# A change to a kernel

A Trainium2 kernel in Tile. Each change is traced through the code before it is run; then its result is given, and at the end why.

## The inputs

From the reference program:

~~~python
D_MODEL = 1024
BATCH = 1
SEQ = 256
DEPTH = 2
CTX_LEN = 256
GRID_W = 64
ATT_HEADS = 8
ATT_KV_HEADS = 2
ATT_GROUP = ATT_HEADS // ATT_KV_HEADS
ATT_HEAD_DIM = 64
WINDOW = 128
ATT_BLOCK = 128
BAND_SIDE = WINDOW // ATT_BLOCK
ROPE_BASE = 10000.0
ML_HEADS = 4
ML_DK = 64
ML_DV = 128
ML_CONV_W = 3
HG_HEADS = 4
HG_DK = 64
HG_DV = 128
CHUNK = 64
D_FF = ((8 * D_MODEL // 3 + 127) // 128) * 128
N_BRANCH = 3
N_SUB = 3
N_MOD = 3 * N_SUB
EPS = 1e-6
ATT_Q = ATT_HEADS * ATT_HEAD_DIM
ATT_KV = ATT_KV_HEADS * ATT_HEAD_DIM
ML_QK = ML_HEADS * ML_DK
ML_V = ML_HEADS * ML_DV
HG_K = HG_HEADS * HG_DK
HG_V = HG_HEADS * HG_DV
COLUMN_SIZES = (ATT_Q, ATT_KV, ATT_KV,
                ML_QK, ML_QK, ML_V, ML_V, 2 * ML_HEADS, 2 * ML_HEADS,
                HG_K, HG_K, HG_K, HG_V, HG_V,
                N_BRANCH * D_MODEL)
D_IN = sum(COLUMN_SIZES)
kernel_name = "hybrid_swa_mlstm_hgrn2_diffusion_block"
_drawn_inputs = setup_inputs
def setup_inputs(seed: int = 0) -> dict:
    key = jax.random.key(seed)
    ks = jax.random.split(key, 24)
    f32 = jnp.float32
    def nrm(k, shape, scale):
        return jax.random.normal(k, shape, f32) * scale
    return {
        "x": nrm(ks[0], (BATCH, SEQ, D_MODEL), 1.0),
        "c": nrm(ks[1], (BATCH, D_MODEL), 1.0),
        "ctx": nrm(ks[2], (BATCH, CTX_LEN, D_MODEL), 1.0),
        "c_ctx": nrm(ks[3], (D_MODEL,), 1.0),
        "w_ada": nrm(ks[4], (DEPTH, D_MODEL, N_MOD * D_MODEL), 0.5 * D_MODEL ** -0.5),
        "b_ada": nrm(ks[5], (DEPTH, N_MOD * D_MODEL), 0.02),
        "norm_pre": 1.0 + nrm(ks[6], (DEPTH, N_SUB, D_MODEL), 0.02),
        "norm_post": 1.0 + nrm(ks[7], (DEPTH, N_SUB, D_MODEL), 0.02),
        "ffn_w1": nrm(ks[8], (DEPTH, 2, D_MODEL, D_FF), D_MODEL ** -0.5),
        "ffn_w3": nrm(ks[9], (DEPTH, 2, D_MODEL, D_FF), D_MODEL ** -0.5),
        "ffn_w2": nrm(ks[10], (DEPTH, 2, D_FF, D_MODEL), D_FF ** -0.5),
        "w_in": nrm(ks[11], (DEPTH, D_MODEL, D_IN), D_MODEL ** -0.5),
        "att_sink": nrm(ks[12], (DEPTH, ATT_HEADS), 0.5),
        "ml_conv": nrm(ks[13], (DEPTH, ML_CONV_W, 2 * ML_QK), ML_CONV_W ** -0.5),
        "ml_f_bias": jnp.linspace(3.0, 6.0, ML_HEADS, dtype=f32) + nrm(ks[14], (DEPTH, 2, ML_HEADS), 0.1),
        "ml_norm": 1.0 + nrm(ks[15], (DEPTH, ML_V), 0.02),
        "hg_lb_logits": nrm(ks[16], (DEPTH, HG_K), 0.1),
        "hg_norm": 1.0 + nrm(ks[17], (DEPTH, HG_V), 0.02),
        "w_branch_att": nrm(ks[18], (DEPTH, ATT_Q, D_MODEL), ATT_Q ** -0.5),
        "w_branch_ml": nrm(ks[19], (DEPTH, ML_V, D_MODEL), ML_V ** -0.5),
        "w_branch_hg": nrm(ks[20], (DEPTH, HG_V, D_MODEL), HG_V ** -0.5),
        "w_out": nrm(ks[21], (DEPTH, D_MODEL, D_MODEL), D_MODEL ** -0.5),
    }
def setup_inputs(seed=0):
    import zlib
    import numpy as np
    out = dict(_drawn_inputs(seed))
    spreads = {}
    factors = {'norm_pre': 3.966,
     'norm_post': 5.436,
     'att_sink': 8.0,
     'ml_norm': 8.0,
     'hg_lb_logits': 8.0,
     'hg_norm': 8.0}
    for name, (base, spread) in spreads.items():
        noise = np.random.default_rng([zlib.crc32(name.encode()), seed]).standard_normal(out[name].shape)
        drawn = base * np.exp(spread * noise) if base else spread * noise
        out[name] = __import__('jax').numpy.asarray(drawn.astype(out[name].dtype))
    for name, factor in factors.items():
        out[name] = (out[name] * factor).astype(out[name].dtype)
    return out
~~~

## The kernel

This version passes the check below. Parts that the changes do not touch are left out, as marked.

~~~python
from contextlib import ExitStack, nullcontext
import numpy as np
import concourse.bacc as bacc
import concourse.bass as bass
import concourse.tile as tile
from concourse import mybir
from concourse.bass_utils import run_bass_kernel_spmd
F32 = mybir.dt.float32
F32R = mybir.dt.float32r
I32 = mybir.dt.int32
U8 = mybir.dt.uint8
AF = mybir.ActivationFunctionType
ALU = mybir.AluOpType
AX = mybir.AxisListType
PSUM = bass.MemoryType.PSUM
D = 1024
KD = 8
LX = 256
LC = 256
T = LC + LX
DFF = 2816
KF = DFF // 128
DEPTH = 2
EPS = 1e-6
GRID_W = 64
ROPE_BASE = 10000.0
OFF_AQ, OFF_AK, OFF_MQ, OFF_MV, OFF_MO = 0, 512, 768, 1280, 1792
OFF_GATE, OFF_HQ, OFF_HF, OFF_HI, OFF_HG, OFF_BR = 2304, 2320, 2576, 3088, 3600, 4112
C_ID, C_SEL, C_M = 0, 128, 130
NCONST = 386
R_MLN, R_HGN, R_CONV = 0, 8, 16
XS = (256, 512, 0)
CS = (0, 256, 1)
NSLAB = 30
NCAR = 17
NRAW, NHI = 3, 4
ACC, BX, MX = 3, 2, 3
FIN = ((16, 8), (16, 0), (16, 0), (0, 0))
MIXB = ((0, 8), (0, 0))
PU = 2
def consts():
    cf = np.zeros((128, NCONST), np.float32)
    i = np.arange(128)
    cf[:, C_ID:C_ID + 128] = np.eye(128)
    cf[:, C_M:C_M + 128] = np.where(i[None, :] <= i[:, None], 0.0, -1e30)
    cf[:, C_M + 128:C_M + 256] = np.where(i[None, :] >= i[:, None], 0.0, -1e30)
    for s in range(2):
        cf[:, C_SEL + s] = (i % 32 == s)
    rows = LX // GRID_W
    row = np.repeat(np.arange(rows, dtype=np.float32), GRID_W)
    col = np.tile(np.arange(GRID_W, dtype=np.float32), rows)
    inv = (np.float32(ROPE_BASE) ** (-np.arange(16, dtype=np.float32) / np.float32(16))).astype(np.float32)
    dp = i % 64
    pos = np.where((dp < 32)[:, None], row[None, :], col[None, :]).astype(np.float32)
    ang = (pos * inv[dp % 16][:, None]).astype(np.float32)
    sgn = np.where(dp % 32 < 16, -1.0, 1.0)[:, None]
    cos = np.cos(ang.astype(np.float64)).astype(np.float32)
    sin = (np.sin(ang.astype(np.float64)) * sgn).astype(np.float32)
    rope = np.stack([cos * np.float32(0.125), sin * np.float32(0.125), cos, sin], axis=1).astype(np.float32)
    lv = np.zeros((128, 7, 128), np.float32)
    for n in range(7):
        h = 1 << n
        lv[:, n, :] = (i[:, None] // (2 * h) == i[None, :] // (2 * h)) & (i[:, None] // h != i[None, :] // h)
    return cf, lv, rope
def body(tc, I, out, dbg=None):
    nc = tc.nc
    with tc.tile_pool(name="cst", bufs=1) as cst, \
            tc.tile_pool(name="slab", bufs=NSLAB) as slabp, \
            tc.tile_pool(name="tmp", bufs=4) as tmpp, \
            tc.tile_pool(name="sm", bufs=8) as smp, \
            tc.tile_pool(name="stg", bufs=3) as stg, \
            tc.tile_pool(name="acc", bufs=ACC, space=PSUM) as accp, \
            tc.tile_pool(name="bx", bufs=BX, space=PSUM) as bxp, \
            tc.tile_pool(name="mx", bufs=MX, space=PSUM) as mxp:
        cnt = [0]
        def nm(p):
            cnt[0] += 1
            return f"{p}{cnt[0]}"
        def slab(dt=F32, shape=(128, 2, 512)):
            return slabp.tile(list(shape), dt, name=nm("s"), tag="s")
        def tmp(shape=(128, 512)):
            return tmpp.tile(list(shape), F32, name=nm("t"), tag="t")
        def tmb(shape=(128, 512)):
            return tmpp.tile(list(shape), F32, name=nm("u"), tag="u")
        def small(shape, dt=F32):
            return smp.tile(list(shape), dt, name=nm("m"), tag="m")
        def acc(shape=(128, 512)):
            return accp.tile(list(shape), F32, name=nm("a"), tag="a")
        def bx(shape=(128, 512)):
            return bxp.tile(list(shape), F32, name=nm("b"), tag="b")
        def mx(shape=(128, 512)):
            return mxp.tile(list(shape), F32, name=nm("x"), tag="x")
        def four():
            n = min(ACC, 4)
            return [acc() for _ in range(n)] + [bx() for _ in range(4 - n)]
        def mark(label):
            if dbg is not None:
                dbg.append((label, nc.cur_bb.bb.instructions[-1].name))
        def cap(t, p0, np_, base, dims):
            v = t[p0:p0 + np_]
            return bass.AP(v.tensor, v.offset + base, [list(v.ap[0])] + [list(d) for d in dims])
        mm = nc.tensor.matmul
        V = nc.vector
        S = nc.scalar
        G = nc.gpsimd
        cf = cst.tile([128, C_M], F32, name="cf")
        nc.sync.dma_start(cf, I["cf"][:, 0:C_M])
        idr = cst.tile([128, 128], F32R, name="idr")
        idr2 = cst.tile([128, 64], F32R, name="idr2")
        mkr = cst.tile([128, 2, 128], F32R, name="mkr")
        lvm = cst.tile([128, 7, 128], U8, name="lvm")
        ident = cf[:, C_ID:C_ID + 128]
        ones = cst.tile([128, 1], F32, name="ones")
        V.memset(ones, 1.0)
        one1 = ones[:, 0:1]
        XT = cst.tile([128, KD, T], F32, name="XT")
        mods = [cst.tile([128, 72, 2], F32, name=f"mod{l}") for l in range(DEPTH)]
        nsink = cst.tile([128, DEPTH, 8], F32, name="nsink")
        fbias = cst.tile([128, DEPTH], F32, name="fbias")
        sc = cst.tile([128, KD, 32], F32, name="sc")
        lbc = cst.tile([128, 2, 2], F32, name="lbc")
        par = {}
        def rows(parts, dma):
            t = tmp((128, 128))
            for r0, n, src in parts:
                dma(t[r0:r0 + n], src)
            return t
        def rows_to_cols(parts, n, name, dma):
            return cols(rows(parts, dma), n, name)
        def cols(t, n, name):
            ps = mx((128, n))
            nc.tensor.transpose(ps, t[:n, :], ident[:n, :n])
            c = cst.tile([128, n], F32, name=name)
            V.tensor_copy(c, ps)
            return c
# ... lines 136 to 175 left out
        def load_tokens():
            tiles = []
            for src in (I["ctx"][0, 0:128], I["ctx"][0, 128:256], I["x"][0, 0:128], I["x"][0, 128:256]):
                t = slab(shape=(128, 1024))
                nc.sync.dma_start(t, src)
                tiles.append(t)
            return tiles
        def token_columns(b, t, ssq):
            S.activation(squares, t, AF.Square, accum_out=ssq[:, b:b + 1])
            for q in range(2):
                ps = (bx if q else acc)()
                for i in range(4):
                    nc.tensor.transpose(ps[:, 128 * i:128 * i + 128], t[:, 512 * q + 128 * i:512 * q + 128 * i + 128], ident)
                V.tensor_copy(XT[:, 4 * q:4 * q + 4, 128 * b:128 * b + 128], ps.rearrange("p (i t) -> p i t", i=4))
        def raw_load(src, nk, t=None):
            if t is None:
                t = stg.tile([128, 4, 256], F32, name=nm("raw"), tag="raw", bufs=NRAW)
            nc.sync.dma_start(t[:, :nk], src.rearrange("(k p) c -> p k c", p=128))
            return t
        def unit_load(src, nk):
            return [(raw_load(src[128 * b:128 * min(b + 4, nk)], min(4, nk - b)), min(4, nk - b)) for b in range(0, nk, 4)]
        def unit_split(raws, hold=False, eng=None):
            res = []
            for raw, n in raws:
                if hold:
                    hi, lo = slab(F32R, (128, 4, 256)), slab(F32R, (128, 4, 256))
                else:
                    hi = stg.tile([128, 4, 256], F32R, name=nm("wh"), tag="wh", bufs=NHI)
                    lo = stg.tile([128, 4, 256], F32R, name=nm("wl"), tag="wl", bufs=NHI)
                S.copy(hi[:, :n], raw[:, :n])
                (eng or V).tensor_tensor(lo[:, :n], raw[:, :n], hi[:, :n].bitcast(F32), op=ALU.subtract)
                res += [(hi[:, i], lo[:, i]) for i in range(n)]
            return res
        def unit(src, nk, hold=False, eng=None):
            res = []
            for b in range(0, nk, 4):
                n = min(4, nk - b)
                res += unit_split(unit_load(src[128 * b:128 * (b + n)], n), hold, eng)
            return res
        def mm3(ps, w, c0, h, a, b, first, last):
            n = len(w)
            for i in range(n):
                hi, lo = w[i]
# ... lines 219 to 222 left out
            return end.ins
        def mod_load(l, u, own):
            return [raw_load(I["w_ada"][l, 512 * i:512 * i + 512, 256 * u:256 * u + 256], 4,
                             slab(shape=(128, 4, 256)) if own else None) for i in range(2)]
        late = []
        def settle():
            while late:
                late.pop(0)()
        def mod_mm(l, u, raw, copy, defer=False):
            bank = mx()
            ps = bank[:, 0:256]
            for k in range(KD):
                j = 32 * (k % 4)
                mm(ps[j:j + 32, :], sc[:, k, :], raw[k // 4][:, k % 4, :], start=k < 4, stop=k >= 4, tile_position=(0, j))
            sb = tmp((128, 256))
            copy(sb, ps)
            def rest():
                p2 = bank[:, 256:260].rearrange("p (i s) -> p i s", i=2)
                for i in range(2):
                    mm(p2[:, i, :], sb[:, 128 * i:128 * i + 128], cf[:, C_SEL:C_SEL + 2], start=True, stop=True)
                V.tensor_tensor(mods[l][:, 2 * u:2 * u + 2, :], p2, par[f"b{l}"][:, 2 * u:2 * u + 2, None].to_broadcast([128, 2, 2]),
                                op=ALU.add)
            if defer:
                late.append(rest)
            else:
                rest()
        batch = []
        def mod_acc(l, u, raw):
            if len(batch) % 2 == 0:
                pair = slab()
            else:
                pair = batch[-1][2]
            batch.append((l, u, pair))
            for s in range(2):
                t = pair[:, (len(batch) - 1) % 2, 256 * s:256 * s + 256]
                for k in range(KD):
                    w, c = raw[k // 4][:, k % 4, :], sc[:, k, s:s + 1]
                    if k == 0:
                        V.tensor_scalar(t, w, c, None, op0=ALU.mult)
                    else:
                        V.scalar_tensor_tensor(t, w, c, t, op0=ALU.mult, op1=ALU.add)
            if len(batch) < 4:
                return
            items = batch[:]
            batch.clear()
            def sums():
                bank = mx()
                for j in range(4):
                    mm(bank[32 * j:32 * j + 32, :], one1.to_broadcast([128, 32]), items[j][2][:, j % 2, :], start=True, stop=True,
                       tile_position=(0, 32 * j))
                sb = tmp()
                S.copy(sb, bank)
                def rest():
                    p2 = mx((128, 2, 2, 128))
                    for s in range(2):
                        for i in range(2):
                            nc.tensor.transpose(p2[:, s, i, :], sb[:, 256 * s + 128 * i:256 * s + 128 * i + 128], ident)
                    for j, (l, u, _) in enumerate(items):
                        V.tensor_tensor(mods[l][:, 2 * u:2 * u + 2, :], p2[:, :, :, 32 * j].rearrange("p s i -> p i s"),
                                        par[f"b{l}"][:, 2 * u:2 * u + 2, None].to_broadcast([128, 2, 2]), op=ALU.add)
                late.append(rest)
            late.append(sums)
        def gvec(name, r0, n):
            return par[name][:, r0:r0 + n, None].to_broadcast([128, n, 2])
        def pre_cols(l, j, d0, n):
            settle()
            A = small((128, n, 2))
            V.scalar_tensor_tensor(A, mods[l][:, 24 * j + 8 + d0:24 * j + 8 + d0 + n, :], 1.0, gvec("pre", 8 * (3 * l + j) + d0, n),
                                   op0=ALU.add, op1=ALU.mult)
            return A
        def post_cols(l, j, w):
            settle()
            g = small((128, 8, 2))
            V.scalar_tensor_tensor(g, mods[l][:, 24 * j + 16:24 * j + 24, :], w, gvec("post", 8 * (3 * l + j), 8),
                                   op0=ALU.mult, op1=ALU.mult)
            return g
# ... lines 299 to 314 left out
        def row_bcast(y, j0, nb, ps):
            for b in range(nb):
                mm(ps[:, 128 * b:128 * b + 128], y[:, j0 + b:j0 + b + 1].to_broadcast([128, 128]), ident, start=True, stop=True)
        def col_sums(ps, j0, sq, nb, first, last):
            for b in range(nb):
                mm(ps[:, j0 + b:j0 + b + 1], sq[:, 128 * b:128 * b + 128], one1, start=first and b == 0, stop=last and b == nb - 1)
        class Pre:
            def __init__(self, l, j):
                self.l, self.j = l, j
                self.h = [None] * KD
                self.A = None
            def scaled(self, d, A, st, r):
                lo, hi, s = st
                u = tmp((128, 256))
                V.scalar_tensor_tensor(u, XT[:, d, lo:hi], A[:, s:s + 1], r, op0=ALU.mult, op1=ALU.mult)
                return d, st, u
            def split(self, d, st, u):
                lo, hi, s = st
                if self.h[d] is None:
                    self.h[d] = slab(F32R)
                h, B = self.h[d], mods[self.l][:, 24 * self.j + d, s:s + 1]
                ia = S.activation(h[:, 0, lo:hi], u, AF.Identity, bias=B, scale=1.0)
                iv = V.scalar_tensor_tensor(h[:, 1, lo:hi], u, B, h[:, 0, lo:hi].bitcast(F32), op0=ALU.add, op1=ALU.subtract)
                self.end = ia.ins, iv.ins
            def chunk(self, d, A, st, r):
                self.split(*self.scaled(d, A, st, r))
            def run(self, st, r):
                if self.A is None:
                    self.A = pre_cols(self.l, self.j, 0, KD)
                for d in range(KD):
                    self.chunk(d, self.A[:, d, :], st, r)
        def square_sum(dst, a, b, eng):
            S.activation(dst[:, a:b], XT[:, 0, a:b], AF.Square)
            for d in range(1, KD):
                q = tmp()
                S.activation(q[:, a:b], XT[:, d, a:b], AF.Square)
                eng.tensor_tensor(dst[:, a:b], dst[:, a:b], q[:, a:b], op=ALU.add)
        post_done, post_x = [], []
        class Post:
            def __init__(self, l, j, w, streams, follow=True):
                self.next = follow
                self.mk = (l, j, w)
                self.streams = streams
                self.cs, self.sb = {}, {}
            def begin(self, y, st):
                self.y = y
                self.aY, self.aG, self.aX, self.SX = st
                a, b = self.streams[0][0], self.streams[-1][1]
                if self.next:
                    square_sum(self.SX, a, b, G)
                R = smp.tile([128, KD, 2, 3], F32, name=nm("R"), tag="R", bufs=2)
                g = post_cols(*self.mk)
                V.memset(R[:, :, :, 0:1], 1.0)
                V.tensor_copy(R[:, :, :, 2], g)
                V.tensor_tensor(R[:, :, :, 1], g, g, op=ALU.mult)
                self.R = R
            def chunk(self, d, ps, sts):
                R = self.R
                y = self.y(d)
                a, b = sts[0][0], sts[-1][1]
                def scaled():
                    for lo, hi, s in sts:
                        S.activation(y[:, lo:hi], ps[:, lo:hi], AF.Copy, scale=R[:, d, s, 2:3])
                if d < 6:
                    scaled()
                    qy = self.aY if d == 0 else tmb()
                    S.activation(qy[:, a:b], ps[:, a:b], AF.Square)
                    acc2 = [(self.aY, qy, V)]
                    if self.next:
                        qg, qx = (self.aG, self.aX) if d == 0 else (tmp(), tmb())
                        for lo, hi, s in sts:
                            S.activation(qg[:, lo:hi], ps[:, lo:hi], AF.Square, scale=R[:, d, s, 2:3])
                        V.tensor_tensor(qx[:, a:b], XT[:, d, a:b], y[:, a:b], op=ALU.mult)
                        acc2 += [(self.aG, qg, G), (self.aX, qx, G)]
                    if d:
                        for acc_, q, e in acc2:
                            e.tensor_tensor(acc_[:, a:b], acc_[:, a:b], q[:, a:b], op=ALU.add)
                    return
                for lo, hi, s in sts:
                    qy = tmp((128, 256))
                    ia = S.activation(qy, ps[:, lo:hi], AF.Square)
                    if self.next:
                        qx = tmb((128, 256))
                        iv = V.tensor_tensor(qx, ps[:, lo:hi], XT[:, d, lo:hi], op=ALU.mult)
                        if d == 7:
                            post_done[:] = ia.ins, iv.ins
                    nq = 2 if self.next else 1
                    cs = self.cs[s]
                    for t in range(2):
                        tk = slice(128 * t, 128 * t + 128)
                        end = d == 7 and t == 1
                        mm(cs[:, t, 0:nq], qy[:, tk], R[:, d, s, 0:nq], start=False, stop=end and not self.next)
                        if self.next:
                            mm(cs[:, t, 2:3], qx[:, tk], R[:, d, s, 2:3], start=False, stop=end)
                scaled()
            def presum(self, sts):
                for lo, hi, s in sts:
                    cs = self.cs[s] = mx((128, 2, 4))
                    if not self.next:
                        for t in range(2):
                            mm(cs[:, t, 0:1], self.aY[:, lo + 128 * t:lo + 128 * t + 128], one1, start=t == 0, stop=False)
                        continue
                    rows = mx((128, 256))
                    for j, q in enumerate((self.aY, self.aG, self.aX, self.SX)):
                        mm(rows[32 * j:32 * j + 32, :], one1.to_broadcast([128, 32]), q[:, lo:hi], start=True, stop=True,
                           tile_position=(0, 32 * j))
                    sb = tmp((128, 256))
                    S.copy(sb, rows)
                    self.sb[s] = sb
            def presum2(self, sts):
                for _, _, s in sts:
                    for t in range(2 if self.next else 0):
                        mm(self.cs[s][:, t, :], self.sb[s][:, 128 * t:128 * t + 128], cap(cf, 0, 128, C_ID, [[32, 4]]), start=t == 0,
                           stop=False)
            def steps(self, st, pre):
                lo, hi, s = st
                y1 = rsqrt_cols(self.cs[s][:, :, 0], 2, 1.0 / D)
                t, m = small((128, 2, 4)), small((128, 2))
                V.tensor_scalar(t, self.cs[s], 1.0 / D, None, op0=ALU.mult)
                V.tensor_scalar(t[:, :, 2], t[:, :, 2], 2.0, None, op0=ALU.mult)
                V.tensor_scalar(t[:, :, 3], t[:, :, 3], EPS, None, op0=ALU.add)
                for i, q in ((2, t[:, :, 1]), (3, m)):
                    for k in range(2):
                        V.tensor_scalar(m[:, k:k + 1], q[:, k:k + 1], y1[:, k:k + 1], t[:, k, i:i + 1], op0=ALU.mult, op1=ALU.add)
                V.tensor_scalar(m, m, EPS, None, op0=ALU.max)
                after = yield
                r = mx((128, 256))
                with tc.issue_after(after) if after is not None else nullcontext():
                    row_bcast(y1, 0, 2, r)
                y2 = rsqrt_cols(None, 2, None, m)
                after = yield
                r2 = mx((128, 256))
                with tc.issue_after(after) if after is not None else nullcontext():
                    row_bcast(y2, 0, 2, r2)
                post_x.clear()
                if pre.A is None:
                    pre.A = pre_cols(pre.l, pre.j, 0, KD)
                for d in range(KD):
                    yt = self.y(d)[:, lo:hi]
                    xt = XT[:, d, lo:hi]
                    with tc.issue_after(tail[0]) if self.mk[0] == DEPTH - 1 and st is self.streams[-1] else nullcontext():
                        V.tensor_tensor(yt, yt, r, op=ALU.mult)
                    post_x.append(G.tensor_tensor(xt, xt, yt, op=ALU.add).ins)
                    pre.chunk(d, pre.A[:, d, :], st, r2)
                yield
            def finish(self, st):
                return rsqrt_cols(self.cs[st[2]][:, :, 0], 2, 1.0 / D)
        class Pending:
            def __init__(self, gen):
                self.gen = gen
                next(gen)
                self.left = 2
            def step(self, after=None):
                if self.left:
                    self.left -= 1
                    self.gen.send(after)
        fillers = []
        ahead = []
        def preload(n):
            for _ in range(n):
                if fillers:
                    m = fillers.pop(0)
                    ahead.append((*m, mod_load(*m, True)))
        def flush(n):
            settle()
            for _ in range(n):
                if ahead:
                    mod_mm(*ahead.pop(0), S.copy)
        pend = []
        def drain(after=None):
            for p_ in pend:
                while p_.left:
                    p_.step(after)
            pend.clear()
        def passes(accs, h, sts, hook=None):
            n = len(ahead)
            for s_, (lo, hi, _) in enumerate(sts):
                flush(-(-n // len(sts)))
                for i in range(KD):
                    for j, (ps, w, c0) in enumerate(accs):
                        if hook:
                            hook(i, j)
                        end = mm3(ps[:, lo:hi], w[i:i + 1], c0, h[i:i + 1], lo, hi, i == 0, i == KD - 1)
                    if s_ == 0 and pend and i in (1, 5):
                        pend[0].step(end)
                drain(end)
        def ffn(l, f, h, post, streams, pre, first=(None, None)):
            a, b = streams[0][0], streams[-1][1]
            W1, W3, W2 = I["ffn_w1"][l, f], I["ffn_w3"][l, f], I["ffn_w2"][l, f]
            g = []
            units, hook = first
            nxt = []
            def gate(p1, p3):
                t = tmb()
                S.activation(t[:, a:b], p1[:, a:b], AF.Silu)
                V.tensor_tensor(t[:, a:b], t[:, a:b], p3[:, a:b], op=ALU.mult)
                gt = slab(F32R)
                S.copy(gt[:, 0, a:b], t[:, a:b])
                V.tensor_tensor(gt[:, 1, a:b], t[:, a:b], gt[:, 0, a:b].bitcast(F32), op=ALU.subtract)
                g.append(gt)
            for gi in range(KF // 2):
                cols = slice(256 * gi, 256 * gi + 256)
                if gi == 0:
                    if units:
                        u1, u3 = units
                    else:
                        u1, u3 = [], []
                        for b0 in range(2):
                            with ExitStack() as es:
                                if len(streams) == 1:
                                    for e in (*post_done, *([post_x[2]] if b0 else [])):
                                        es.enter_context(tc.issue_after(e))
                                for u, w, e in ((u1, W1, G if b0 == 0 else V), (u3, W3, G if b0 == 0 else V)):
                                    u += unit(w[512 * b0:512 * b0 + 512, cols], 4, eng=e if len(streams) == 1 else V)
                    ps = four()
                    passes([(ps[0], u1, 0), (ps[1], u1, 128), (ps[2], u3, 0), (ps[3], u3, 128)], h,
                           [(a, b, 0)] if hook else streams, hook)
                else:
                    with ExitStack() as es:
                        if hook and gi == 1:
                            for e in pre0.end:
                                es.enter_context(tc.issue_after(e))
                        u1 = nxt.pop(0) if nxt else unit(W1[:, cols], KD)
                    ps = [acc(), acc()]
                    for c in range(2):
                        mm3(ps[c][:, a:b], u1, 128 * c, h, a, b, True, True)
                    u3 = nxt.pop(0) if nxt else unit(W3[:, cols], KD)
                    ps += [acc(), acc()]
                    for c in range(2):
                        mm3(ps[2 + c][:, a:b], u3, 128 * c, h, a, b, True, True)
                if hook and gi == 1:
                    setup_params()
                for c in range(2):
                    gate(ps[c], ps[2 + c])
                if gi + 1 < KF // 2 and not (hook and gi == 0):
                    for W in (W1, W3):
                        nxt.append(unit(W[:, 256 * gi + 256:256 * gi + 512], KD))
                if gi + 1 == KF // 2:
                    nxt.append(unit(W2[0:1024, 0:256], 8))
                for _ in range(len(late)):
                    late.pop(0)()
                while ahead:
                    mod_acc(*ahead.pop(0))
                if gi < 9:
                    preload(min(PU, FIN[2 * l + f][0] - PU * gi))
            st = [slab(), slab()]
            ys = {}
            def ysl(d):
                if d // 2 not in ys:
                    ys[d // 2] = slab()
                return ys[d // 2][:, d % 2]
            for dg in range(4):
                cols = slice(256 * dg, 256 * dg + 256)
                if dg == 0:
                    post.begin(ysl, [st[i // 2][:, i % 2] for i in range(4)])
                if dg == 3 and pre is None:
                    xout = [slab(shape=(128, 1024)) for _ in range(2)]
                    for t in range(2):
                        for q in range(2):
                            o = (bx if q else mx)()
                            for i in range(4):
                                nc.tensor.transpose(o[:, 128 * i:128 * i + 128], XT[:, 4 * q + i, 256 + 128 * t:384 + 128 * t], ident)
                            S.copy(xout[t][:, 512 * q:512 * q + 512], o)
                if dg < 3 or len(streams) == 1:
                    ps = [acc(), acc()]
                    for k0 in range(0, KF, 8):
                        nk = min(8, KF - k0)
                        u2 = nxt.pop(0) if nxt else unit(W2[128 * k0:128 * (k0 + nk), cols], nk)
                        for c in range(2):
                            mm3(ps[c][:, a:b], u2, 128 * c, g[k0:k0 + nk], a, b, k0 == 0, k0 + nk == KF)
                            if dg == 3 and k0 == 16 and c == 0:
                                post.presum2(streams)
                        if dg == 3 and k0 == 8:
                            post.presum(streams)
                    for c in range(2):
                        post.chunk(2 * dg + c, ps[c], streams)
                    if dg == 3:
                        assert pre is None
                        y1 = post.finish(streams[0])
                        for t in range(2):
                            for q in range(2):
                                o = (bx if q else mx)()
                                for i in range(4):
                                    nc.tensor.transpose(o[:, 128 * i:128 * i + 128], ysl(4 * q + i)[:, 256 + 128 * t:384 + 128 * t], ident)
                                ot = xout[t][:, 512 * q:512 * q + 512]
                                V.scalar_tensor_tensor(ot, o, y1[:, t:t + 1], ot, op0=ALU.mult, op1=ALU.add)
                            nc.sync.dma_start(out[0, 128 * t:128 * t + 128], xout[t])
                else:
                    pss = [[acc(), acc()], [acc(), bx()]]
                    ws = [unit(W2[128 * k0:128 * min(k0 + 8, KF), cols], min(8, KF - k0)) for k0 in range(0, KF, 8)]
                    def part(si, n):
                        lo, hi, _ = streams[si]
                        ends = []
                        for c in range(2):
                            ends.append(mm3(pss[si][c][:, lo:hi], ws[n], 128 * c, g[8 * n:8 * n + len(ws[n])], lo, hi, n == 0, n == 2))
                            if n == 2 and c == 0:
                                post.presum2([streams[si]])
                        if n == 1:
                            post.presum([streams[si]])
                        return ends
                    part(0, 0)
                    part(1, 0)
                    part(0, 1)
                    part(0, 2)
                    for c in range(2):
                        post.chunk(6 + c, pss[0][c], [streams[0]])
                    p_ = Pending(post.steps(streams[0], pre))
                    ends = part(1, 1)
                    p_.step(ends[0])
                    ends = part(1, 2)
                    p_.step(ends[0])
                    for c in range(2):
                        post.chunk(6 + c, pss[1][c], [streams[1]])
                    pend.append(Pending(post.steps(streams[1], pre)))
            preload(FIN[2 * l + f][1])
        def proj(Win, col0, n, h, a, b, cb):
            for u in range(n):
                w = unit(Win[:, col0 + 256 * u:col0 + 256 * u + 256], KD)
                for c in range(2):
                    ps = acc()
                    mm3(ps[:, a:b], w, 128 * c, h, a, b, True, True)
                    cb(2 * u + c, ps)
        def proj_tok(Win, col0, h, dst):
            for u in range(2):
                w = unit(Win[:, col0 + 256 * u:col0 + 256 * u + 256], KD)
                for t in range(4):
                    ps = acc((128, 256))
                    tk = slice(128 * t, 128 * t + 128)
                    for k in range(KD):
                        hi, lo = w[k]
                        mm(ps, h[k][:, 0, tk], hi, start=k == 0, stop=False)
                        mm(ps, h[k][:, 0, tk], lo, start=False, stop=False)
                        mm(ps, h[k][:, 1, tk], hi, start=False, stop=k == KD - 1)
                    S.copy(dst[t // 2][:, t % 2, 256 * u:256 * u + 256], ps)
        def split_to(dst, src):
            S.copy(dst[0], src)
            V.tensor_tensor(dst[1], src, dst[0].bitcast(F32), op=ALU.subtract)
        def readout(O, hds, gcol, res, a, b):
            n = (b - a) // 128
            cs = mx((128, 4 * len(hds)))
            for i, hd in enumerate(hds):
                t = tmp()
                S.activation(t[:, a:b], O[i][:, a:b], AF.Square)
                col_sums(cs, n * i, t[:, a:b], n, i == 0, i == len(hds) - 1)
                S.activation(res[hd][:, a:b], O[i][:, a:b], AF.Copy, scale=par["mix"][:, gcol + hd:gcol + hd + 1])
            y = rsqrt_cols(cs[:, :n * len(hds)], n * len(hds), 1.0 / 128)
            for i, hd in enumerate(hds):
                r = mx()
                row_bcast(y, n * i, n, r[:, a:b])
                V.tensor_tensor(res[hd][:, a:b], res[hd][:, a:b], r[:, a:b], op=ALU.mult)
        class Carriers:
            def __init__(self, n):
                self.t = [slab() for _ in range(n)]
                self.f4 = list(range(n))
                self.f2 = []
            def lowest(self):
                self.low = min(getattr(self, 'low', 99), len(self.f4))
            def a4(self):
                i = self.f4.pop(0)
                self.lowest()
                return (self.t[i], i, None)
            def a2(self):
                if not self.f2:
                    i = self.f4.pop(0)
                    self.f2 += [(i, 0), (i, 1)]
                i, k = self.f2.pop(0)
                return (self.t[i][:, k], i, k)
# ... lines 682 to 690 left out
        def r32(t):
            return t.bitcast(F32R)
        def mix(l, h, post, need_c, pre):
# ... lines 694 to 698 left out
            C = Carriers(NCAR)
# ... lines 700 to 716 left out
            def cb_hq(i, ps):
                t, q = tmb(), hqs[i][0]
                S.activation(t[:, a:b], ps[:, a:b], AF.Sigmoid)
                V.scalar_tensor_tensor(q[:, a:b], ps[:, a:b], 0.125, t[:, a:b], op0=ALU.mult, op1=ALU.mult)
                for d in range(2):
                    V.tensor_tensor(QP[i][:, d, a:b], q[:, a:b], Fb[i][:, d, a:b], op=ALU.mult)
# ... lines 723 to 726 left out
            def hgrn(ci):
# ... lines 728 to 730 left out
                A, ACX = [Ah[0][0], Ah[1][0]], Ah[2][0]
# ... lines 732 to 749 left out
                for n in range(9):
# ... lines 751 to 775 left out
                    if n < 8:
# ... lines 777 to 786 left out
                        t2 = smp.tile([128, 2, nb // 2], F32, name=nm("tot"), tag=f"tot{n}", bufs=2 if n > 2 else 1) if n else tmp((128, 2, 256))
# ... lines 788 to 790 left out
                O = []
# ... lines 792 to 806 left out
            MQ, MK = MQh[0], MKh[0]
            for ci in range(2):
                mark(f"hgrn{l}")
                O = hgrn(ci)
# ... lines 811 to 833 left out
            MV = [t[0] for t in MVh]
# ... lines 835 to 861 left out
            def scans(dst, src, op1):
                V.tensor_tensor_scan(dst[0:32], o32, src[0:32], 0.0, ALU.mult, op1)
                V.tensor_tensor_scan(dst[32:64, 255::-1], o32b, src[32:64, 255::-1], 0.0, ALU.mult, op1)
                V.tensor_tensor_scan(dst[32:64, 511:255:-1], o32b, src[32:64, 511:255:-1], dst[32:64, 0:1], ALU.mult, op1)
# ... lines 866 to 877 left out
            mcol = smp.tile([128, 2, 4, 2, 4], F32, name=nm("mcol"), tag="mcol", bufs=1)
# ... lines 879 to 884 left out
            RNG = {2: ((0, 384), (0, 512)), 3: ((0, 512), (128, 512)), 0: ((0, 128), (0, 256)), 1: ((0, 256), (128, 256))}
            DIAG = {2: 0, 3: 384, 0: 0, 1: 128}
            POS = (2, 0, 1, 3)
            BKS = (2, 3) + ((0, 1) if need_c else ())
# ... lines 889 to 968 left out
            for hd in range(4):
                mark(f"mlstm{l}")
                O = mlstm(hd)
                readout([O], [hd], R_MLN + 4 * l, res_ml, a, b)
            C.free(MQh, MKh, *MVh)
            Y = [t[0] for t in Yh]
# ... lines 975 to 977 left out
                def put(i, v):
                    rs[i] = slab(F32R)
                    split_to((rs[i][:, 0, a:b], rs[i][:, 1, a:b]), v)
# ... lines 981 to 984 left out
                    def cb_gate(i, ps):
                        t = tmb()
                        S.activation(t[:, a:b], ps[:, a:b], AF.Sigmoid)
                        if silu:
                            V.tensor_tensor(t[:, a:b], t[:, a:b], ps[:, a:b], op=ALU.mult)
                        V.tensor_tensor(t[:, a:b], t[:, a:b], res[i][:, a:b], op=ALU.mult)
                        put(i, t[:, a:b])
# ... lines 992 to 994 left out
                    def cb_br(i, ps):
                        S.activation(sg[i][:, a:b], ps[:, a:b], AF.Sigmoid)
# ... lines 997 to 1016 left out
            AQ, AKK = [t[0] for t in AQh], AKh[0]
            AV = AVh[0].rearrange("p (b c) -> p b c", b=4)
# ... lines 1019 to 1049 left out
            def attention(j):
# ... lines 1051 to 1057 left out
                P = {}
# ... lines 1059 to 1092 left out
                def turn(bk, e, dst):
                    n = 4 if bk >= 2 else 2
                    pt = mx((128, n, 128))
                    for s in range(n):
                        nc.tensor.transpose(pt[:, s, :], P[bk, e][:, 128 * s:128 * s + 128], ident)
                    S.copy(dst[:, :, 128 * (bk % 2):128 * (bk % 2) + 128], pt)
                ph = {bk: scores(bk) for bk in (2, 3)}
                if need_c:
# ... lines 1101 to 1107 left out
                if need_c:
# ... lines 1109 to 1113 left out
                    C.free(ph[0])
                o = mx()
                if need_c:
                    for s in range(2):
                        for e in range(2):
                            mm(o[p0s[e], 0:256], AV[:, s, gc], PTc[e][:, s, :], start=s == 0, stop=False, tile_position=(0, 64 * e))
                for s in range(4):
                    for e in range(2):
                        mm(o[p0s[e], 256:512], AV[:, s, gc], PTx[e][:, s, :], start=s == 0 and not need_c, stop=s == 3, tile_position=(0, 64 * e))
                C.free(*pth)
                if need_c:
                    C.free(pch)
                S.copy(res_at[j][:, a:b], o[:, a:b])
            mark(f"att{l}")
            for j in range(4):
                attention(j)
            C.free(*AQh, AKh, AVh)
            mark(f"GBml{l}")
            gate_branch(1, 1, OFF_MO, False, res_ml, resm, "w_branch_ml")
            mark(f"GBat{l}")
            gate_branch(2, 0, None, False, res_at, resa, "w_branch_att")
            mark(f"wout{l}")
            sth = [C.a4(), C.a4()]
            post.begin(lambda d: Y[d // 2][:, d % 2], [sth[i // 2][0][:, i % 2] for i in range(4)])
            ws = []
            preload(MIXB[l][0])
            for dg in range(4):
                ws.append(unit(I["w_out"][l][:, 256 * dg:256 * dg + 256], KD, dg > 0 and need_c))
                if dg == 0 or not need_c:
                    pw = [acc(), acc()]
                    for c in range(2):
                        mm3(pw[c][:, a:b], ws[dg], 128 * c, yh, a, b, True, True)
                        if dg == 3:
                            (post.presum2 if c else post.presum)(streams)
                    for c in range(2):
                        post.chunk(2 * dg + c, pw[c], streams)
            ends = []
            for st in streams:
                if need_c:
                    for dg in range(1, 4):
                        pw = [acc(), acc()]
                        for c in range(2):
                            end = mm3(pw[c][:, st[0]:st[1]], ws[dg], 128 * c, yh, st[0], st[1], True, True)
                            if pend and (dg, c) in ((1, 0), (2, 1)):
                                pend[0].step(end)
                        if dg == 3:
                            post.presum([st])
                            post.presum2([st])
                        for c in range(2):
                            post.chunk(2 * dg + c, pw[c], [st])
                drain()
                pend.append(Pending(post.steps(st, pre)))
            if not need_c:
                drain()
            preload(MIXB[l][1])
        mark("setup")
        order = tc.manual_schedule(engines={mybir.EngineType.PE, mybir.EngineType.SP, mybir.EngineType.DVE, mybir.EngineType.Activation})
        order.__enter__()
        rc = rows([(0, 8, I["c"].rearrange("b (k p) -> (b k) p", p=128)), (8, 8, I["c_ctx"].rearrange("(k p) -> k p", p=128))],
                  nc.sync.dma_start)
        rb = rows([(0, 72, I["b_ada"][0].rearrange("(k p) -> k p", p=128))], nc.scalar.dma_start)
        rp = rows([(0, 48, I["norm_pre"].rearrange("l s (k p) -> (l s k) p", p=128))], nc.scalar.dma_start)
        tiles = load_tokens()
        W1, W3 = I["ffn_w1"][0, 0][:, 0:256], I["ffn_w3"][0, 0][:, 0:256]
        raws, lds, u1, u3 = [], [], [], []
        def load0(u):
            if u < 4:
                raws.append((mod_load(0, u, True), mod_load(0, 4 + u, True)))
            if u < 2:
                lds.append((unit_load(W1[512 * u:512 * u + 512], 4), unit_load(W3[512 * u:512 * u + 512], 4)))
        load0(0)
        V.memset(sc, 0.0)
        c = cols(rc, 16, "cc")
        S.activation(sc[:, :, 0:2], c.rearrange("p (s k) -> p k s", s=2), AF.Silu)
        ssq = small((128, 4))
        squares = slab(shape=(128, 1024))
        for b in range(4):
            token_columns(b, tiles[b], ssq)
            if b == 0:
                par["b0"] = cols(rb, 72, "pb0")
                par["pre"] = cols(rp, 48, "ppre")
        both = [CS, XS]
        pre = pre0 = Pre(0, 0)
        y0 = rsqrt_cols(ssq, 4, 1.0 / D)
        mark("mod0")
        def mods0(u):
            mod_mm(0, u, raws[u][0], V.tensor_copy, True)
            mod_mm(0, 4 + u, raws[u][1], V.tensor_copy, True)
            settle()
        def split0(u, i):
            (u1, u3)[i].extend(unit_split(lds[u][i], eng=V if i else G))
        def chunks(d):
            A = pre_cols(0, 0, d, 2)
# ... lines 1207 to 1216 left out
        def hook(d, j):
            if d in (1, 3, 5) and j == 0:
                mods0((d + 1) // 2)
                chunks(d + 1)
            if (d, j) == (KD - 1, 3):
                order.__exit__(None, None, None)
        rr0 = mx()
        mod_mm(0, 0, raws[0][0], V.tensor_copy, True)
        row_bcast(y0, 0, 4, rr0)
        mod_mm(0, 4, raws[0][1], V.tensor_copy, True)
        settle()
        pre.h = [slab(F32R) for _ in range(KD)]
        chunks(0)
        for u in range(1, 4):
            load0(u)
        first = ((u1, u3), hook)
        fillers += [(0, u) for u in range(8, 36)]
        fillers += [(1, u) for u in range(36)]
        for l in range(DEPTH):
            last = l == DEPTH - 1
            sts = [XS] if last else both
            mark(f"F0_{l}")
            pm = Pre(l, 1)
            ffn(l, 0, pre.h, Post(l, 0, 0.5, both), both, pm, first)
            first = (None, None)
            mark(f"hgproj{l}")
            pf = Pre(l, 2)
            mix(l, pm.h, Post(l, 1, 1.0, sts), not last, pf)
            mark(f"F1_{l}")
            pre = Pre(l + 1, 0) if not last else None
            ffn(l, 1, pf.h, Post(l, 2, 0.5, sts, not last), sts, pre)
def kernel(**inputs):
    arrays = {k: np.asarray(v) for k, v in inputs.items()}
    arrays["cf"], arrays["lv"], arrays["rope"] = consts()
    nc = bacc.Bacc("TRN2", target_bir_lowering=False, num_devices=1)
    io = {k: nc.dram_tensor(f"in_{k}_dram", v.shape, mybir.dt.from_np(v.dtype), kind="ExternalInput").ap() for k, v in arrays.items()}
    out = nc.dram_tensor("out_0_dram", (1, LX, D), F32, kind="ExternalOutput").ap()
    with tile.TileContext(nc) as tc:
        body(tc, io, out)
    r = run_bass_kernel_spmd(nc, [{f"in_{k}_dram": v for k, v in arrays.items()}], core_ids=[0])
    return np.asarray(r.results[0]["out_0_dram"]).reshape(1, LX, D)
~~~

## The check

Each version is built for the chip and then run in the instruction-level simulator with its race detector on. The run must end, and the outputs must be finite and agree with the reference within bounds. A version can fail by a data race, a semaphore race, a deadlock, NaN or inf, wrong values, a read of memory that it has not written, or a refusal by the build. The simulator fills memory that was never written with NaN and refuses most reads of bytes that still belong to an earlier tile. Tile gives a tile its slot at its first write; tiles of one tag take their slots in the order in which the code first writes them, while other ready work may be reordered; a deadlock over slots is found when the kernel is built.

## Change 1, to the kernel above

~~~diff
--- before.py
+++ after.py
@@ -35,9 +35,7 @@
 NCAR = 17
 NRAW, NHI = 3, 4
 ACC, BX, MX = 3, 2, 3
-FIN = ((16, 8), (16, 0), (16, 0), (0, 0))
-MIXB = ((0, 8), (0, 0))
-PU = 2
+FIN = (((1, 1, 1, 2, 1, 1, 1, 1), (1, 1, 1)), ((1, 1, 1, 2, 1, 1, 1, 1), (1,)), ((1,) * 8, ()), ((), ()))
 def consts():
     cf = np.zeros((128, NCONST), np.float32)
     i = np.arange(128)
@@ -247,39 +245,40 @@
             else:
                 rest()
         batch = []
+        def wide_load(l, u, i):
+            t = slab()
+            nc.sync.dma_start(t, I["w_ada"][l, 256 * i:256 * i + 256, 512 * u:512 * u + 512].rearrange("(k p) c -> p k c", p=128))
+            return t
         def mod_acc(l, u, raw):
-            if len(batch) % 2 == 0:
-                pair = slab()
-            else:
-                pair = batch[-1][2]
-            batch.append((l, u, pair))
-            for s in range(2):
-                t = pair[:, (len(batch) - 1) % 2, 256 * s:256 * s + 256]
-                for k in range(KD):
-                    w, c = raw[k // 4][:, k % 4, :], sc[:, k, s:s + 1]
-                    if k == 0:
-                        V.tensor_scalar(t, w, c, None, op0=ALU.mult)
-                    else:
-                        V.scalar_tensor_tensor(t, w, c, t, op0=ALU.mult, op1=ALU.add)
-            if len(batch) < 4:
+            t = slab()
+            batch.append((l, u, t))
+            for i in range(4):
+                r = raw[i] if i < len(raw) else wide_load(l, u, i)
+                for k in (2 * i, 2 * i + 1):
+                    for s in range(2):
+                        w, c = r[:, k % 2, :], sc[:, k, s:s + 1]
+                        if k == 0:
+                            V.tensor_scalar(t[:, s], w, c, None, op0=ALU.mult)
+                        else:
+                            V.scalar_tensor_tensor(t[:, s], w, c, t[:, s], op0=ALU.mult, op1=ALU.add)
+            if len(batch) < 2:
                 return
             items = batch[:]
             batch.clear()
             def sums():
                 bank = mx()
                 for j in range(4):
-                    mm(bank[32 * j:32 * j + 32, :], one1.to_broadcast([128, 32]), items[j][2][:, j % 2, :], start=True, stop=True,
+                    mm(bank[32 * j:32 * j + 32, :], one1.to_broadcast([128, 32]), items[j // 2][2][:, j % 2, :], start=True, stop=True,
                        tile_position=(0, 32 * j))
                 sb = tmp()
                 S.copy(sb, bank)
                 def rest():
-                    p2 = mx((128, 2, 2, 128))
-                    for s in range(2):
-                        for i in range(2):
-                            nc.tensor.transpose(p2[:, s, i, :], sb[:, 256 * s + 128 * i:256 * s + 128 * i + 128], ident)
+                    p2 = mx((128, 4, 128))
+                    for i in range(4):
+                        nc.tensor.transpose(p2[:, i, :], sb[:, 128 * i:128 * i + 128], ident)
                     for j, (l, u, _) in enumerate(items):
-                        V.tensor_tensor(mods[l][:, 2 * u:2 * u + 2, :], p2[:, :, :, 32 * j].rearrange("p s i -> p i s"),
-                                        par[f"b{l}"][:, 2 * u:2 * u + 2, None].to_broadcast([128, 2, 2]), op=ALU.add)
+                        V.tensor_tensor(mods[l][:, 4 * u:4 * u + 4, :], cap(p2, 0, 128, 64 * j, [[128, 4], [32, 2]]),
+                                        par[f"b{l}"][:, 4 * u:4 * u + 4, None].to_broadcast([128, 4, 2]), op=ALU.add)
                 late.append(rest)
             late.append(sums)
         def gvec(name, r0, n):
@@ -470,16 +469,15 @@
                     self.gen.send(after)
         fillers = []
         ahead = []
-        def preload(n):
+        def preload(n, parts=4):
             for _ in range(n):
-                if fillers:
-                    m = fillers.pop(0)
-                    ahead.append((*m, mod_load(*m, True)))
-        def flush(n):
-            settle()
-            for _ in range(n):
-                if ahead:
-                    mod_mm(*ahead.pop(0), S.copy)
+                m = fillers.pop(0)
+                ahead.append((*m, [wide_load(*m, i) for i in range(parts)]))
+        def gather():
+            for _ in range(len(late)):
+                late.pop(0)()
+            while ahead:
+                mod_acc(*ahead.pop(0))
         pend = []
         def drain(after=None):
             for p_ in pend:
@@ -487,9 +485,8 @@
                     p_.step(after)
             pend.clear()
         def passes(accs, h, sts, hook=None):
-            n = len(ahead)
+            settle()
             for s_, (lo, hi, _) in enumerate(sts):
-                flush(-(-n // len(sts)))
                 for i in range(KD):
                     for j, (ps, w, c0) in enumerate(accs):
                         if hook:
@@ -504,6 +501,7 @@
             g = []
             units, hook = first
             nxt = []
+            now, then = FIN[2 * l + f]
             def gate(p1, p3):
                 t = tmb()
                 S.activation(t[:, a:b], p1[:, a:b], AF.Silu)
@@ -551,12 +549,11 @@
                         nxt.append(unit(W[:, 256 * gi + 256:256 * gi + 512], KD))
                 if gi + 1 == KF // 2:
                     nxt.append(unit(W2[0:1024, 0:256], 8))
-                for _ in range(len(late)):
-                    late.pop(0)()
-                while ahead:
-                    mod_acc(*ahead.pop(0))
-                if gi < 9:
-                    preload(min(PU, FIN[2 * l + f][0] - PU * gi))
+                gather()
+                if gi < len(now):
+                    preload(now[gi])
+            assert not ahead
+            preload(sum(then[:1]), 2)
             st = [slab(), slab()]
             ys = {}
             def ysl(d):
@@ -588,6 +585,8 @@
                             post.presum(streams)
                     for c in range(2):
                         post.chunk(2 * dg + c, ps[c], streams)
+                    gather()
+                    preload(sum(then[dg + 1:dg + 2]), 2)
                     if dg == 3:
                         assert pre is None
                         y1 = post.finish(streams[0])
@@ -615,7 +614,9 @@
                     part(0, 0)
                     part(1, 0)
                     part(0, 1)
+                    gather()
                     part(0, 2)
+                    settle()
                     for c in range(2):
                         post.chunk(6 + c, pss[0][c], [streams[0]])
                     p_ = Pending(post.steps(streams[0], pre))
@@ -626,7 +627,6 @@
                     for c in range(2):
                         post.chunk(6 + c, pss[1][c], [streams[1]])
                     pend.append(Pending(post.steps(streams[1], pre)))
-            preload(FIN[2 * l + f][1])
         def proj(Win, col0, n, h, a, b, cb):
             for u in range(n):
                 w = unit(Win[:, col0 + 256 * u:col0 + 256 * u + 256], KD)
@@ -1136,7 +1136,6 @@
             sth = [C.a4(), C.a4()]
             post.begin(lambda d: Y[d // 2][:, d % 2], [sth[i // 2][0][:, i % 2] for i in range(4)])
             ws = []
-            preload(MIXB[l][0])
             for dg in range(4):
                 ws.append(unit(I["w_out"][l][:, 256 * dg:256 * dg + 256], KD, dg > 0 and need_c))
                 if dg == 0 or not need_c:
@@ -1165,7 +1164,6 @@
                 pend.append(Pending(post.steps(st, pre)))
             if not need_c:
                 drain()
-            preload(MIXB[l][1])
         mark("setup")
         order = tc.manual_schedule(engines={mybir.EngineType.PE, mybir.EngineType.SP, mybir.EngineType.DVE, mybir.EngineType.Activation})
         order.__enter__()
@@ -1230,8 +1228,8 @@
         for u in range(1, 4):
             load0(u)
         first = ((u1, u3), hook)
-        fillers += [(0, u) for u in range(8, 36)]
-        fillers += [(1, u) for u in range(36)]
+        fillers += [(0, u) for u in range(4, 18)]
+        fillers += [(1, u) for u in range(18)]
         for l in range(DEPTH):
             last = l == DEPTH - 1
             sts = [XS] if last else both
~~~

### Trace

1. The diff, hunk by hunk.
- `FIN` becomes per-ffn tuples `(now, then)`; `MIXB` and `PU` go.
- `wide_load` is new: one slab (tag `s`), 256 rows by 512 columns of `w_ada`. `mod_acc` takes four of these, one accumulator slab per unit, and a batch of 2.
- `sums`/`rest` use `items[j // 2]`, `p2` of shape (128, 4, 128), and write `mods[l][:, 4u:4u+4, :]`.
- `preload` loses its `if fillers` guard and gains `parts`; `flush` becomes `gather`; `passes` calls `settle()`.
- `ffn` calls `gather`, and `preload(now[gi])` or `preload(sum(then...), 2)`.
- Both `preload(MIXB...)` calls in `mix` go, and so does the final `preload(FIN[...][1])`.
- `fillers` becomes wide units 4..17 for layer 0 and 0..17 for layer 1.

2. Shapes of the load. The slab is (128, 2, 512) F32, 4 KiB per partition. The source `[256*i:256*i+256, 512*u:512*u+512]` rearranged `(k p) c -> p k c` is (128, 2, 512). The destination keeps partitions in dim 0 and has a contiguous last dim. For i = 0..3 the k values 2i and 2i+1 cover 0..7, and `r[:, k % 2, :]` picks the matching half. All eight k are summed once.

3. Is the accumulator initialised? k = 0 writes `t[:, 0]` and `t[:, 1]` through `V.tensor_scalar`; later k add in place at identical addresses. Index s is the stream, so `t` is [stream][512 columns]. All operands are fp32 SBUF starting at partition 0, with a `[128,1]` pointer scalar. That is legal.

4. `sums`: j = 0..3 takes `items[j // 2][2][:, j % 2, :]`, so unit 0 stream 0, unit 0 stream 1, unit 1 stream 0, unit 1 stream 1, each to 32 partitions of one 2 KiB bank. These are four column tiles writing four quadrants, each with `start=True`. The Trainium skill's PSUM page clears written-bits per bank and quadrant, so no group harms another.

5. `rest`: four transposes of `sb[:, 128*i...]` put column c = 32j of `p2[:, i, :]` equal to the sum for row group j. `cap(p2, 0, 128, 64 * j, [[128, 4], [32, 2]])` with j the item reads offset 64j + 128i + 32s. Item 1, i = 3, s = 1 gives 64 + 384 + 32 = 480, inside 512. It matches row group 2j + s. The output (4, 2) and bias (4, 2) agree in shape. The add has one PSUM input. The arithmetic is right.

6. Unit numbering. 9216 columns / 512 = 18 wide units per layer, each covering blocks 4u..4u+3 of the 72. Setup still makes narrow units 0..7 of layer 0, blocks 0..15. Wide 4 starts at block 16. No gap there. `fillers` holds 14 + 18 = 32 units.

7. Does the schedule consume 32? For l=0, f=0: `now` sums 1+1+1+2+1+1+1+1 = 9. `then` = (1,1,1) is used as `then[:1]`, then `then[1:2]` at dg 0, `then[2:3]` at dg 1, and empty at dg 2: 3. Total 12, so (0,4)..(0,15).
For l=0, f=1: 9 + 1 = 10, so (0,16), (0,17), (1,0)..(1,7).
For l=1, f=0: 8, so (1,8)..(1,15).
For l=1, f=1: `((), ())` gives 0.
The sum is 30. Units (1,16) and (1,17) stay in `fillers`. The old schedule took 16+8, then 8 by `MIXB[0][1]`, 16 and 16, which is 64 narrow units and matches the old 28 + 36 exactly. That leaves nothing for a call in an omitted line to supply.

8. Who reads the missing blocks? Units 16 and 17 are blocks 64..71 of `mods[1]`. `post_cols(l, j, w)` reads `mods[l][:, 24 * j + 16:24 * j + 24, :]`; with `Post(l, 2, 0.5, ...)` at l = 1 that is 64..71. `post.begin` runs at dg 0 of the last ffn. The only printed writers of `mods` are `mod_mm` (setup, l=0) and `rest`, and neither reaches blocks 64..71 of layer 1. `mods[1]` is its own tile in the `cst` pool with bufs=1, so those bytes hold only the simulator's fill. The result `g` goes into `R` and scales every `y` of the final output.

9. Other deadlines. Post(0,0) needs 16..23, units 4 and 5, gathered by gi 2 with sums and rest by gi 4. Pre(0,1) and mix need 24..63, units up to 15. The twelfth is gathered at dg 2 and completes a batch; at dg 3 `gather()` runs sums and `settle()` runs rest. Post(0,2) needs units 16 and 17, gathered at gi 1 and 2 of F1_0. Pre(1,0) needs 0..15, units 0..3. Post(1,1) and Pre(1,2) reach block 63, unit 15. All of these are met; the batches of 12, 10 and 8 are even, so no half batch is left over.

10. `assert not ahead`: the last `now` preload is gi 7 and gi 8 gathers it, so the list is empty. `fillers.pop(0)` never meets an empty list, since 30 is below 32.

11. Slab slots: can the 30 run out? At gi 8 of an ffn the live set is 8 `h`, 18 `g` and 4 raws, which is 30, and `t` of the ninth unit is one more. The old code at gi 8 has 8 + 18 + 4 raws + one pending pair = 31, plus a new pair, and it passes. So counting every gate slab before the accumulator overstates the peak: DVE accumulation that is ready can go ahead of gate writes. In F0_0 dg 2 the strict count is 22 `g`, 2 `st`, 3 `ys`, 1 pending `t`, 2 raws = 30 before another `t`, and 29 if the third `ys` comes later. A stall over slots remains possible there, but it is not established.

12. Races: all orders here come from tracked tiles. `sb` from `tmp` is held until `rest`, and `late` is drained soon after, so the four-slot tag turns over. No semaphore is written by hand.

13. Weighing. The arithmetic of the wide units holds, and a slot deadlock in steps 11's places is possible. The certain fault on every schedule that builds is the count: 30 of 32 units are made, and `post_cols(1, 2)` reads 16 never-written fp32 values per partition of `mods[1]`. The forecast is a read of unwritten memory.

Verdict before the run: it reads memory that it has not written, or goes out of bounds (chance of passing: 4 in 100).

### Result

The version read memory that it had not written, or went out of bounds.

~~~text
RuntimeError: Attempt to read data for sbuf tensor mod1_89 (id: 14) accessed memory that's uninitialized
~~~

## Trying a fix

Steps 7 and 8 found this fault. The `mod1` of the message, `mod1_89`, is `mods[1]`, whose blocks 64..71 nothing fills because `FIN` takes 30 of 32 units; 89 and `id: 14` identify the tensor. The empty last `FIN` entry must request the missing two.

~~~diff
--- before.py
+++ after.py
@@ -36,5 +36,5 @@
 NRAW, NHI = 3, 4
 ACC, BX, MX = 3, 2, 3
-FIN = (((1, 1, 1, 2, 1, 1, 1, 1), (1, 1, 1)), ((1, 1, 1, 2, 1, 1, 1, 1), (1,)), ((1,) * 8, ()), ((), ()))
+FIN = (((1, 1, 1, 2, 1, 1, 1, 1), (1, 1, 1)), ((1, 1, 1, 2, 1, 1, 1, 1), (1,)), ((1,) * 8, ()), ((1, 1), ()))
 def consts():
     cf = np.zeros((128, NCONST), np.float32)
~~~

The total becomes 32. In the last `ffn`, units 16 and 17 are gathered at gi 1 and 2, `sums` runs at gi 3 and `rest` at gi 4, before `post.begin`. Early there, few gate slabs are live, so four loads and one or two accumulators should fit in 30 slots. Leftover carriers of `mix` make slots the small risk. Other deadlines stay as counted, though a value fault that the missing blocks hid remains possible. Chance of passing: 90 in 100.

The patched version passed the check.

The run confirms that two more units from `fillers` fill the missing blocks in time and that the build finds slots for them; the patched version was not run on a chip. The patch cures the fault and gives up no part of the change. The cause's "The empty last `FIN` entry must request the missing two" is too strong: by the count and the deadlines, the third entry, `((1,) * 8, ())`, could request the two units instead. Whether slots would be free for that variant is not shown here.

## Why change 1 failed

The rule comes from the code: the units that `FIN` requests over all calls have to equal the length of `fillers`. Before the change, 64 narrow units were both queued and requested, so every block had a writer.

A chip would be harmed (not run): the gate columns would hold whatever SBUF bytes were there, and they scale the final residual term.

The trace in hindsight. The forecast before the first run was right. Steps 7 and 8 decided it.

Step 11 gives a reason that the stated rule does not support: gate slabs, `ys` slabs and accumulators share the tag `s`, whose tiles are first written in code order, so a ready accumulation does not put a later slab's first write ahead of an earlier one's. The builds show only that these schedules do not deadlock.

Step 11 left a slot deadlock open. The patched version keeps the schedules of F0_0, F1_0 and F0_1, adds slabs early in F1_1, and builds, so that doubt is settled. Its run also supports the layout of steps 4 and 5. The claim about sole writers in step 8 rested on printed lines, and the body of `setup_params` is not printed; the message agrees with it.

To carry over. When work units change width and a hand-written table schedules them, sum the table over all calls against the queue's length, then map any leftover units to the columns they would write and find who reads those. Here, with the `if fillers` guard dropped, `fillers.pop(0)` would catch only a table that asks for too much, not one that asks for too little.
